# A change to a kernel

A Trainium2 kernel in Tile. Each change is traced through the code before it is run; then its result is given, and at the end why.

## The inputs

From the reference program:

~~~python
D_MODEL = 1024
BATCH = 1
SEQ = 1024
DEPTH = 2
DEC_BATCH = 8
DEC_SEQ = 1
PAST_LEN = 4096
PAGE_SIZE = 128
N_META = 16
N_A_LAYERS = DEPTH // 2
N_B_LAYERS = DEPTH - N_A_LAYERS
NORM_EPS = 1e-6
GDN_HEADS = 8
GDN_DK = 128
GDN_DV = 128
GDN_CONV = 4
GDN_CHUNK = 64
GDN_KEY = GDN_HEADS * GDN_DK
GDN_VAL = GDN_HEADS * GDN_DV
GDN_QKV = 2 * GDN_KEY + GDN_VAL
GDN_IN = GDN_QKV + GDN_VAL + 2 * GDN_HEADS
MLA_HEADS = 8
MLA_Q_LORA = 384
MLA_KV_LORA = 256
MLA_NOPE = 128
MLA_ROPE = 64
MLA_V = 128
MLA_SCALE = 1.0 / math.sqrt(MLA_NOPE + MLA_ROPE)
ROPE_THETA = 10000.0
Q_BLOCK = 128
D_FF = 2816
FFN_CONV = 3
kernel_name = 'yoco_gdn_mla_convffn_step'
~~~

The reference program's inputs, by name, type and shape:

~~~text
x_prompt: float32 [1, 1024, 1024]
x_sample: float32 [8, 1, 1024]
state_delta_S: float32 [1, 8, 8, 128, 128]
state_delta_conv: float32 [1, 8, 3, 3072]
state_ffn_conv: float32 [2, 8, 2, 5632]
cache_kv_latent: float32 [320, 128, 256]
cache_k_rope: float32 [320, 128, 64]
page_table: int32 [8, 32]
meta_tokens: float32 [16, 1024]
a_norm_pre: float32 [1, 1024]
a_norm_post: float32 [1, 1024]
a_w_in: float32 [1, 1024, 4112]
a_conv_w: float32 [1, 4, 3072]
a_log: float32 [1, 8]
a_dt_bias: float32 [1, 8]
a_out_norm: float32 [1, 128]
a_w_out: float32 [1, 1024, 1024]
kv_norm: float32 [1024]
kv_w_a: float32 [1024, 320]
kv_a_norm: float32 [256]
kv_w_uk: float32 [256, 8, 128]
kv_w_uv: float32 [256, 8, 128]
b_norm_pre: float32 [1, 1024]
b_norm_post: float32 [1, 1024]
b_w_q_a: float32 [1, 1024, 384]
b_q_a_norm: float32 [1, 384]
b_w_q_b: float32 [1, 384, 1536]
b_w_out: float32 [1, 1024, 1024]
f_norm_pre: float32 [2, 1024]
f_norm_post: float32 [2, 1024]
f_w_up: float32 [2, 1024, 5632]
f_conv_w: float32 [2, 3, 5632]
f_conv_b: float32 [2, 5632]
f_w_down: float32 [2, 2816, 1024]
~~~

## The kernel

This version passes the check below. Parts that the changes do not touch are left out, as marked.

~~~python
import heapq
import math
from contextlib import ExitStack
import numpy as np
import concourse.bass as bass
import concourse.tile as tile
from concourse import mybir
from concourse._compat import with_exitstack
F32 = mybir.dt.float32
F32R = mybir.dt.float32r
I32 = mybir.dt.int32
AF = mybir.ActivationFunctionType
ALU = mybir.AluOpType
AX = mybir.AxisListType
PSUM = bass.MemoryType.PSUM
DRAM = bass.MemoryType.DRAM
P = 128
D = 1024
KT = D // P
NS = 8
NM = 16
SEQ = 1024
NP = NM + SEQ
T = NS + NP
CH = [(0, 280), (280, 384), (664, 384)]
ORD = (1, 2, 0)
BLK = [(0, 24)] + [(24 + 128 * i, 128) for i in range(8)]
EPS = 1e-6
H = 8
QKV = 3072
C = 116
NCK = 9
PADT = C * NCK
FF = 2816
NFT = FF // P
KVL = 256
ROPE = 64
QL = 384
PAST = 4096
PAGE = 128
CA = 0.4
CA0 = 0.65
CL = 1.25
RL = 0.65
TA = 1.1
TB = 2.0
TX = 1.0
TY = 1.7
LAG = 2
HA = 0.9
HB = 0.01
PTB = 4
SCALE = 1.0 / math.sqrt(192.0)
DKS = 128 ** -0.5
@with_exitstack
def tile_step(ctx: ExitStack, tc: tile.TileContext, I, O, stop=None):
    nc = tc.nc
    V, A, G, PE, SP = nc.vector, nc.scalar, nc.gpsimd, nc.tensor, nc.sync
    def bc(ap, shape):
        while len(ap.shape) < len(shape):
            ap = ap.unsqueeze(len(ap.shape))
        return ap.to_broadcast(shape)
    cp = ctx.enter_context(tc.tile_pool(name="const", bufs=1))
    xs_ = {}
# ... lines 65 to 75 stand in the diff
        xp = es.enter_context(tc.tile_pool(name="acc", bufs=1, side="right", reuse_waits="tile"))
        xs_["acc"] = es
        return [xp.tile([P, KT, n], F32, name=f"acc{c}") for c, (_, n) in enumerate(CH)]
    dp = ctx.enter_context(tc.tile_pool(name="scratch", bufs=1, space=DRAM))
    wg = ctx.enter_context(tc.tile_pool(name="w", bufs=2, side="right"))
    ug = ctx.enter_context(tc.tile_pool(name="u", bufs=3, side="right"))
    mg = ctx.enter_context(tc.tile_pool(name="mm", bufs=2, space=PSUM))
    def utile(nm):
        return ug.tile([P, 388], F32, tag="u", name=nm)
    def mtile(nm):
        return mg.tile([P, 512], F32, tag="mm", name=nm)
    epst = cp.tile([P, 1], F32, name="epst")
    G.memset(epst, EPS)
    def rsqrt(dst, src, scale, n=P):
        A.activation(dst, src, AF.Ln, bias=epst[:n], scale=scale)
        A.activation(dst, dst, AF.Exp, scale=-0.5)
    ident = cp.tile([P, P], F32, name="ident")
    SP.dma_start(ident, I["c_ident"])
    ones = cp.tile([P, P], F32, name="ones")
    G.memset(ones, 1.0)
    xh, xl = open_x("xa", ORD)
    x_d = dp.tile([P, KT, T], F32, name="x_d")
    RS = cp.tile([P, T], F32, name="RS")
    vec = cp.tile([P, 80], F32, name="vec")
    vcol = {}
    fcv = cp.tile([P, 2, 4, 2 * NFT], F32, name="fcv")
    acv = cp.tile([P, 96], F32, name="acv")
    def load_tokens(xt, bi):
        if bi == 0:
            SP.dma_start(xt[0:NS, :], I["x_sample"].rearrange("b o d -> (b o) d"))
            SP.dma_start(xt[NS:NS + NM, :], I["meta_tokens"])
        else:
            SP.dma_start(xt, I["x_prompt"][0, 128 * (bi - 1):128 * bi, :])
    def act_set():
        tc.keep_in_program_order(A.preload_act_table_set("natural_log_exp_and_others"))
    def silu(*ts):
        for t in ts:
            A.activation(t, t, AF.Silu)
        act_set()
    def vc(nm, k=0):
        return vec[:, vcol[nm] + k:vcol[nm] + k + 1]
    def wsplit(pool, st, kt, m, fold, tag, out=None):
        if fold is not None:
            fo = vec[:, vcol[fold]:vcol[fold] + kt]
            G.tensor_tensor(st, st, bc(fo, [P, kt, m]), op=ALU.mult)
        if out is None:
            hi = pool.tile([P, KT * P], F32R, tag=tag + "h", name="wh")
            lo = pool.tile([P, KT * P], F32R, tag=tag + "l", name="wl")
        else:
            hi, lo = out(), out()
        hi, lo = (t[:, :kt * m].rearrange("p (k m) -> p k m", k=kt) for t in (hi, lo))
        A.copy(hi, st)
        V.tensor_tensor(lo, st, hi, op=ALU.subtract)
        return hi, lo
    def wprep(pool, src, kt, m, fold=None, tag="w", out=None):
        st = pool.tile([P, KT * P], F32, tag=tag + "s", name="ws", bufs=1)[:, :kt * m].rearrange("p (k m) -> p k m", k=kt)
# ... lines 132 to 139 left out
    def prep(n):
        if n < len(tiles) and n not in prepped:
            h, ti = tiles[n]
            col = 1024 * ti + P * h
            prepped[n] = wprep(wg, I["a_w_in"][0, :, col:col + P].rearrange("(k p) m -> p k m", p=P), KT, P, fold="a_pre")
    A.preload_act_table_set("natural_log_exp_and_others")
    with tc.tile_pool(name="init", bufs=2, reuse_waits="tile") as ip, \
            tc.tile_pool(name="initps", bufs=2, space=PSUM, reuse_waits="tile") as ipp:
        rows = ip.tile([P, P], F32, name="rows", bufs=1)
        arow = ip.tile([96, P], F32, name="arow", bufs=1)
        def params(spec, conv):
            r0 = r = 8 if len(vcol) else 0
            for nm, ap, k in spec:
                A.dma_start(rows[r:r + k, :], ap.rearrange("(k p) -> k p", p=P))
                vcol[nm] = r
# ... lines 155 to 158 left out
            PE.transpose(pt[:, 0, :r], rows[:r, :], ident[:r, :r])
            V.tensor_copy(vec[:, r0:r], pt[:, 0, r0:r])
            if conv:
                PE.transpose(pt[:, 1, :96], arow, ident[:96, :96])
                V.tensor_copy(acv, pt[:, 1, :96])
        for bi, (t0, n) in enumerate(BLK):
            xt = ip.tile([P, D], F32, name="xt", bufs=4)
            load_tokens(xt, bi)
            if bi == 1:
                params([("a_pre", I["a_norm_pre"][0], 8)], False)
                prep(0)
            elif bi == 2:
                prep(1)
            elif bi == 8:
# ... lines 173 to 179 left out
            sqt = ip.tile([P, D], F32, name="sqt", bufs=1)
            ss = ip.tile([P, 1], F32, name="ss")
            A.activation(sqt[:n], xt[:n], AF.Square, accum_out=ss[:n])
            rsqrt(ss[:n], ss[:n], 1.0 / D, n)
            V.tensor_scalar(xt[:n], xt[:n], ss[:n], None, op0=ALU.mult)
            c = [i for i, (a, m) in enumerate(CH) if a <= t0 < a + m][0]
            o = t0 - CH[c][0]
            for hf in range(2):
                px = ipp.tile([P, 4, P], F32, name="px", bufs=4)
                for k in range(4):
                    PE.transpose(px[:, k, :n], xt[:n, (4 * hf + k) * P:(4 * hf + k + 1) * P], ident[:n, :n])
                (V.tensor_copy if hf and bi % 2 else A.copy)(xh[c][:, 4 * hf:4 * hf + 4, o:o + n], px[:, :, :n])
                V.tensor_tensor(xl[c][:, 4 * hf:4 * hf + 4, o:o + n], px[:, :, :n],
                                xh[c][:, 4 * hf:4 * hf + 4, o:o + n], op=ALU.subtract)
    def mm3(ps, wh, wl, ah, al, start, stop):
        PE.matmul(ps, wh, ah, start=start, stop=False)
        PE.matmul(ps, wh, al, start=False, stop=False)
        PE.matmul(ps, wl, ah, start=False, stop=stop)
    def proj(ps, wh, wl, c):
        for k in range(KT):
            mm3(ps, wh[:, k, :], wl[:, k, :], xh[c][:, k, :], xl[c][:, k, :], k == 0, k == KT - 1)
    def stat(pp, aps, n, dst, dim):
        sm = utile("st_sum")
        for k, a in enumerate(aps):
            sq = utile("st_sq") if k else sm
            A.activation(sq[:, :n], a, AF.Square)
            if k:
                V.tensor_tensor(sm[:, :n], sm[:, :n], sq[:, :n], op=ALU.add)
        ps = pp("st_ps")
        PE.matmul(ps[:, :n], ones, sm[:, :n], start=True, stop=True)
        rsqrt(dst, ps[:, :n], 1.0 / dim)
    def boundary(pp, wide, c, wname, split=True, store=False, defer=False):
        t0, n = CH[c]
        a_ = acc[c]
        def pair(t):
            return t[:, :2 * n].rearrange("p (a b) -> p a b", a=2)
        def add_sq(sm, k):
            sq = wide("sq") if k else sm
            A.activation(pair(sq), a_[:, k:k + 2, :], AF.Square)
            if k:
                V.tensor_tensor(sm[:, :2 * n], sm[:, :2 * n], sq[:, :2 * n], op=ALU.add)
        def finish(sm, out, ahead):
            ps = pp("st_ps")
            with tc.high_priority(ahead):
                for j in range(2):
                    i = PE.matmul(ps[:, :n], ones, sm[:, j * n:j * n + n], start=(j == 0), stop=(j == 1))
                    if not ahead:
                        tc.keep_in_program_order(i)
            rsqrt(out, ps[:, :n], 1.0 / D)
        def residual(k):
            ts = wide("xr")
            ts = [(pair(ts[0]), slice(k, k + 2))] if len(ts) == 1 else [(t[:, :n], k + j) for j, t in enumerate(ts)]
            for t, ks in ts:
                SP.dma_start(t, x_d[:, ks, t0:t0 + n])
# ... lines 234 to 236 left out
        for k in range(0, KT, 2):
            add_sq(sm, k)
        finish(sm, r[:, :n], 2000)
        for k in range(0, KT, 2):
            res = residual(k)
            V.tensor_tensor(a_[:, k:k + 2, :], a_[:, k:k + 2, :], r[:, :n].unsqueeze(1).to_broadcast([P, 2, n]), op=ALU.mult)
            for j in range(2):
                V.scalar_tensor_tensor(a_[:, k + j, :], a_[:, k + j, :], vc(wname, k + j), res[j],
                                       op0=ALU.mult, op1=ALU.add)
# ... lines 246 to 248 left out
        for k in range(0, KT, 2):
            A.copy(xh[c][:, k:k + 2, :], a_[:, k:k + 2, :])
            add_sq(sm, k)
            G.tensor_tensor(xl[c][:, k:k + 2, :], a_[:, k:k + 2, :], xh[c][:, k:k + 2, :], op=ALU.subtract)
            if store:
                SP.dma_start(x_d[:, k:k + 2, t0:t0 + n], a_[:, k:k + 2, :])
# ... lines 255 to 257 left out
    def outp(w, src_d, groups, pool, p0, p1, first=False, skip=0, ob=4):
        def span(c):
            t0, n = CH[c]
            return (t0, n, 0) if c else (t0 + skip, n - skip, skip)
        def prep(g):
            return [wprep(wg, w[P * h:P * h + P, :].rearrange("p (k m) -> p k m", m=P), KT, P, out=out) for h, out in g]
# ... lines 264 to 266 left out
        for gi, g in enumerate(groups):
            ws = nxt or prep(g)
            dq = (p1 - p0) * len(g) / tot
            for ci, c in enumerate(ORD):
                t0, n, s = span(c)
                yield q0 + dq * ci / 3.0
                hl = []
                for h, _ in g:
                    t = utile("of")
                    SP.dma_start(t[:, :n], src_d[h][:, t0:t0 + n])
                    oh, ol = (pool.tile([P, 384], F32R, tag="og" + x, name="og" + x, bufs=ob)[:, :n] for x in "hl")
                    A.copy(oh, t[:, :n])
                    V.tensor_tensor(ol, t[:, :n], oh, op=ALU.subtract)
                    hl.append((oh, ol))
                for m in range(KT):
                    yield q0 + dq * (8 * ci + m) / 24.0
                    ps = mtile("psop")
                    for i in range(len(g)):
                        mm3(ps[:, :n], ws[i][0][:, m, :], ws[i][1][:, m, :], hl[i][0], hl[i][1], i == 0, i == len(g) - 1)
                    a = acc[c][:, m, s:]
                    if first and gi == 0:
                        A.copy(a, ps[:, :n])
                    else:
                        V.tensor_tensor(a, a, ps[:, :n], op=ALU.add)
# ... lines 291 to 293 left out
    def dump(nm):
        with tc.tile_pool(name="dump", bufs=1) as pool:
            for c, (t0, n) in enumerate(CH):
                tt = pool.tile([P, KT, 384], F32, name="dumpt")
                V.tensor_tensor(tt[:, :, :n], xh[c], xl[c], op=ALU.add)
                SP.dma_start(O[nm][:, :, t0:t0 + n], tt[:, :, :n])
# ... lines 300 to 307 left out
    es = ExitStack()
    gp = es.enter_context(tc.tile_pool(name="gconst", bufs=1, reuse_waits="tile"))
    psA = es.enter_context(tc.tile_pool(name="gps", bufs=3, space=PSUM, reuse_waits="tile"))
    psS = es.enter_context(tc.tile_pool(name="gsq", bufs=2, space=PSUM, reuse_waits="tile"))
    psB = es.enter_context(tc.tile_pool(name="gso", bufs=1, space=PSUM, reuse_waits="tile"))
# ... lines 313 to 330 left out
    zp = es.enter_context(tc.tile_pool(name="gz", bufs=1, reuse_waits="tile"))
    hp = es.enter_context(tc.tile_pool(name="ghead", bufs=1, reuse_waits="tile"))
    rp = es.enter_context(tc.tile_pool(name="ggrp", bufs=2, reuse_waits="tile"))
    for g in range(6):
        srow = hp.tile([24, 512], F32, tag="Kh", name="srow", bufs=2)
        SP.dma_start(srow, I["state_delta_conv"][0, :, :, 512 * g:512 * g + 512].rearrange("s r c -> (s r) c"))
        ps = psA.tile([P, 512], F32, tag="g", name="psst")
        for j in range(4):
            PE.transpose(ps[:, 24 * j:24 * j + 24], srow[:, P * j:P * j + P], ident[:24, :24])
        V.tensor_copy(stT[:, 4 * g:4 * g + 4, :], ps[:, :96].rearrange("p (a b) -> p a b", b=24))
    SP.dma_start(O["s_delta_conv"][0, :, 0:2, :], I["state_delta_conv"][0, :, 1:3, :])
    def gates():
# ... lines 343 to 360 left out
        wh, wl = wprep(wg, I["a_w_in"][0, :, 4096:4112].rearrange("(k p) m -> p k m", p=P), KT, 16, fold="a_pre",
                       out=lambda: hp.tile([P, KT * 16], F32R, tag="E", name="wab", bufs=2))
        for c, (t0, n) in enumerate(CH):
            yield 0.25 + 0.15 * c
            ps = psA.tile([P, 512], F32, tag="g", name="psab")
            proj(ps[:16, :n], wh, wl, c)
            A.copy(abT[:, t0:t0 + n], ps[:16, :n])
        def softplus_g(g, x, tmp):
# ... lines 369 to 371 left out
            V.tensor_scalar(tmp, tmp, 1.0, None, op0=ALU.add)
            A.activation(tmp, tmp, AF.Ln)
            V.scalar_tensor_tensor(g, x, 0.0, tmp, op0=ALU.max, op1=ALU.add)
        yield 0.6
        gt = gtile(1)
        ps = psA.tile([P, NCK, 16], F32, tag="g", name="psabt")
        for k in range(NCK):
            PE.transpose(ps[:C, k, :], abT[:, NS + C * k:NS + C * k + C], ident[:16, :16])
        ps8 = psA.tile([P, 16], F32, tag="g", name="psab8")
        PE.transpose(ps8[:NS, :], abT[:, 0:NS], ident[:16, :16])
        xa = gtile(2)
        tmp = gtile(3)
        V.tensor_tensor(xa, ps[:C, :, 0:8], dtb[:C].unsqueeze(1).to_broadcast([C, NCK, H]), op=ALU.add)
        softplus_g(gt, xa, tmp)
        V.tensor_tensor(gt, gt, nea[:C].unsqueeze(1).to_broadcast([C, NCK, H]), op=ALU.mult)
        V.tensor_tensor(gt, gt, gmask, op=ALU.mult)
        x8 = part(304, NS, H)
        t8 = part(312, NS, H)
        V.tensor_tensor(x8, ps8[:NS, 0:8], dtb[:NS], op=ALU.add)
# ... lines 391 to 400 left out
        PE.matmul(ps1[:C], ones[:C, :C], gt, start=True, stop=True)
# ... lines 402 to 404 left out
        for t, x in ((bt, ps[:C, :, 8:16]), (be8, ps8[:NS, 8:16])):
            A.activation(t, x, AF.Exp, scale=-1.0)
            V.tensor_scalar(t, t, 1.0, None, op0=ALU.add)
            V.reciprocal(t, t)
        V.tensor_scalar(nbt, bt, -1.0, None, op0=ALU.mult)
        ps = psA.tile([P, C], F32, tag="g", name="psgct")
        PE.transpose(ps[:NCK * H, :], gc.rearrange("c k h -> c (k h)"), ident[:C, :C])
# ... lines 412 to 414 left out
    def late_params():
        for l in range(2):
            for j in range(4):
# ... lines 418 to 422 left out
                PE.transpose(pt, frow, ident[:2 * NFT, :2 * NFT])
                V.tensor_copy(fcv[:, l, j, :], pt)
    live = {}
    def inproj(n0, n1, p0, p1):
# ... lines 427 to 429 left out
        for i, (n, c) in enumerate(units):
# ... lines 431 to 433 left out
            t0, m = CH[c]
# ... lines 435 to 448 left out
            wh, wl, y, last = live[n]
            ps = mtile("psu")
            proj(ps[:, :m], wh, wl, c)
            if c == 0:
                prep(n + 1)
            if ti == 3:
                A.copy(y[:, t0:t0 + m], ps[:, :m])
# ... lines 456 to 460 left out
            if c == 0:
# ... lines 462 to 465 left out
                A.copy(u[:, 35:35 + m - NS], ps[:, NS:m])
                G.tensor_copy(cs[:, ti, 0:8], us[:, :, 3])
                L, o = 32 + m - NS, 0
            else:
                G.tensor_copy(u[:, 0:3], last)
                A.copy(u[:, 3:3 + m], ps[:, :m])
                L, o = m, 24 + t0
            last = u[:, L:L + 3]
            live[n] = wh, wl, y, last
            if c == 2:
                G.tensor_copy(cs[:, ti, 8:11], last)
            A.activation(y[:, o:o + L], u[:, 0:L], AF.Copy, scale=acv[:, tl:tl + 1])
            for j in range(1, 4):
                V.scalar_tensor_tensor(y[:, o:o + L], u[:, j:j + L], acv[:, 24 * j + tl:24 * j + tl + 1], y[:, o:o + L],
                                       op0=ALU.mult, op1=ALU.add)
# ... lines 481 to 485 left out
    def sum_sq(dst, ps, g):
        sq = rp.tile([C, P], F32, tag="sq", name="sq")
        for i in range(3):
            A.activation(sq, ps[:C, i, :], AF.Square, accum_out=dst[:, 3 * g + i:3 * g + i + 1])
    def chunks(h, p0, p1):
# ... lines 491 to 496 left out
        U = hp.tile([C, NCK, C], F32, tag="U", name="U", bufs=2)
# ... lines 498 to 536 left out
        for b, (b0, b1) in enumerate(BB):
            SP.dma_start(u4[b, :b1 - b0, :, :b1 - b0], U[b0:b1, :, b0:b1])
# ... lines 539 to 545 left out
        for g in range(3):
# ... lines 547 to 549 left out
            for i in range(3):
                PE.transpose(ps[:C, i, :], ck(qt, 3 * g + i), ident)
# ... lines 552 to 560 left out
        rsqrt(frq, ssq, 1.0, C)
        V.tensor_scalar(frq, frq, DKS, None, op0=ALU.mult)
        V.tensor_tensor(frq2, frq, frq, op=ALU.mult)
        yield pos(0.45)
        ps = psA.tile([P, 3, P], F32, tag="g", name="pscs")
        for ti in range(3):
            PE.transpose(ps[:11, ti, :], hd["cs"][:, ti, :], ident)
        csT = rp.tile([11, 3, P], F32, tag="qkv8", name="csT")
        A.copy(csT, ps[:11])
        SP.dma_start(O["s_delta_conv"][0, :, 2, :].rearrange("s (t c) -> s t c", t=3)[:, :, P * h:P * h + P], csT[0:8])
        SP.dma_start(O["p_delta_conv"][0, 0].rearrange("s (t c) -> s t c", t=3)[:, :, P * h:P * h + P], csT[8:11])
        ps = psA.tile([P, 3, P], F32, tag="g", name="psq8")
        for i, t in enumerate((qt, kt, vt)):
            PE.transpose(ps[:NS, i, :], t[:, 0:29:4], ident)
        qkv8 = hd["qkv8"] = rp.tile([NS, 3, P], F32, tag="qkv8", name="qkv8")
        A.copy(qkv8, ps[:NS])
# ... lines 577 to 588 left out
        for b, (b0, b1) in enumerate(BB):
            SP.dma_start(X[b0:b1, :, b0:b1], x4[b, :b1 - b0, :, :b1 - b0])
# ... lines 591 to 596 left out
        for g in range(3):
# ... lines 598 to 604 left out
            A.copy(R[g][32:64, :, 0:32], psr[g][32:64, :, 0:32])
            A.copy(R[g][96:C, :, 0:32], psr[g][96:C, :, 0:32])
# ... lines 607 to 619 left out
        for g in range(3):
            ps = psA.tile([P, 3, P], F32, tag="g", name="psv")
            for i in range(3):
                PE.transpose(ps[:C, i, :], ck(vt, 3 * g + i), ident)
            A.copy(Vt[:, 3 * g:3 * g + 3, :], ps[:C])
        for g in range(3):
# ... lines 626 to 630 left out
            A.copy(R[g][64:C], psr[g][64:C])
# ... lines 632 to 640 left out
        for g in range(3):
# ... lines 642 to 653 left out
            A.copy(wT[:, gs, :], ps)
    def recur(h, p0, p1):
# ... lines 656 to 663 left out
        for g in range(3):
            gs = slice(3 * g, 3 * g + 3)
            pso = psB.tile([P, 3, P], F32, tag="o", name="pso")
            for i in range(3):
# ... lines 668 to 671 left out
                else:
# ... lines 673 to 676 left out
                    V.scalar_tensor_tensor(vn, p1_[:C, :], nbt[:, k, h:h + 1], uB[:, k, :], op0=ALU.mult, op1=ALU.add)
# ... lines 678 to 681 left out
                if S is None:
                    A.copy(Sn, p2)
                else:
                    V.scalar_tensor_tensor(Sn, S, egl[:, k:k + 1], p2, op0=ALU.mult, op1=ALU.add)
# ... lines 686 to 688 left out
            for i in range(3):
                A.activation(sq, pso[:C, i, :], AF.Square, accum_out=f[:, i:i + 1])
            V.tensor_tensor(f, f, frq2[:, gs], op=ALU.mult)
            rsqrt(f, f, 1.0 / P, C)
# ... lines 693 to 696 left out
            for i in range(3):
                PE.transpose(ps[:, C * i:C * i + C], on[:, i, :], ident[:C, :C])
# ... lines 699 to 701 left out
            V.scalar_tensor_tensor(og[:, :n], ps[:, :n], vc("a_out"), hd["z"][:, o0:o0 + n], op0=ALU.mult, op1=ALU.mult)
            SP.dma_start(og_d[h][:, o0:o0 + n], og[:, :n])
        SP.dma_start(O["p_delta_S"][0, 0, h], S)
# ... lines 705 to 707 left out
        for i in range(2):
            A.activation(sq[:, i, :], qkv8[:, i, :], AF.Square, accum_out=s2[:, i:i + 1])
        rsqrt(s2, s2, 1.0, NS)
# ... lines 711 to 713 left out
        ps = psB.tile([P, 2, NS], F32, tag="o", name="ps8t")
        for i in range(2):
            PE.transpose(ps[:, i, :], qkv8[:, i, :], ident[:NS, :NS])
# ... lines 717 to 723 left out
        V.scalar_tensor_tensor(vn, p8[0:NS, :], neg8[:, h:h + 1], qkv8[:, 2, :], op0=ALU.mult, op1=ALU.add)
# ... lines 725 to 730 left out
        A.activation(o8, p8[32:32 + NS, :], AF.Copy)
# ... lines 732 to 734 left out
        V.tensor_reduce(qk, sq[:, 0, :], axis=AX.X, op=ALU.add)
        V.scalar_tensor_tensor(o8, vn, qk, o8, op0=ALU.mult, op1=ALU.add)
        A.activation(sq[:, 0, :], o8, AF.Square, accum_out=qk)
        rsqrt(qk, qk, 1.0 / P, NS)
        V.tensor_scalar(o8, o8, qk, None, op0=ALU.mult)
        yield pos(0.85)
        ps = psB.tile([P, NS], F32, tag="o", name="pso8")
        PE.transpose(ps, o8, ident[:NS, :NS])
        og8 = rp.tile([P, NS], F32, tag="og8", name="og8")
        V.scalar_tensor_tensor(og8, ps, vc("a_out"), hd["z"][:, 0:NS], op0=ALU.mult, op1=ALU.mult)
        SP.dma_start(og_d[h][:, 0:NS], og8)
        for s in range(NS):
# ... lines 747 to 749 left out
            V.scalar_tensor_tensor(Ss[:, s, :], Ss[:, s, :], egB[:, s, h:h + 1], vr[:, s, :], op0=ALU.mult, op1=ALU.add)
        SP.dma_start(O["s_delta_S"][0, :, h].rearrange("s k v -> k s v"), Ss)
    def merge(*streams):
        q = []
        for i, g in enumerate(streams):
# ... lines 755 to 762 left out
    def tail_a(p0, p1):
        nonlocal acc, ogp
        yield p0
        xs_["es"].close()
        acc = open_acc()
        ogp = esr.enter_context(tc.tile_pool(name="ogt", bufs=4, side="right", reuse_waits="tile"))
        yield from outp(w, og_d, (((0, None), (1, None)), ((2, wxt), (3, wxt))), ogp, p0, p1, True)
    def wxt():
        return ogp.tile([P, D], F32R, tag="wx", name="wx", bufs=4)
# ... lines 772 to 774 left out
    def tail_b(p0, p1):
        for bi, (t0, n) in enumerate(BLK):
            yield p0 + (p1 - p0) * bi / 9
            xt = hp.tile([P, D], F32, tag="U", name="xt", bufs=2)
            load_tokens(xt, bi)
            for k0 in range(0, KT, 3):
                q = min(3, KT - k0)
                px = psA.tile([P, 3, P], F32, tag="g", name="pxr")
                for k in range(q):
                    PE.transpose(px[:, k, :n], xt[:n, (k0 + k) * P:(k0 + k + 1) * P], ident[:n, :n])
                xo = rp.tile([P, 3, P], F32, tag="KG", name="xo")
                A.copy(xo[:, :q, :n], px[:, :q, :n])
                SP.dma_start(x_d[:, k0:k0 + q, t0:t0 + n], xo[:, :q, :n])
    acc = ogp = None
# ... lines 789 to 798 left out
    if stop == "og":
        esr.close()
        xs_["acc"].close()
        es.close()
        for h in range(H):
            SP.dma_start(O["dbg"][h], og_d[h])
# ... lines 805 to 807 left out
    es.close()
    xh, xl = open_x("xf")
    def boundaries(wname):
        with ExitStack() as es:
            bp = es.enter_context(tc.tile_pool(name="bnd", bufs=1, reuse_waits="tile"))
            xp = es.enter_context(tc.tile_pool(name="bxr", bufs=2, reuse_waits="tile"))
            stp = es.enter_context(tc.tile_pool(name="bst", bufs=2, space=PSUM, reuse_waits="tile"))
            def wide(nm):
                if nm == "xr":
                    return [xp.tile([P, 768], F32, tag=nm, name=nm)]
                return bp.tile([P, 768], F32, tag=nm, name=nm, bufs=1 if nm[1].isdigit() else 2)
            for c in ORD:
                boundary(lambda nm: stp.tile([P, 512], F32, tag="st", name=nm), wide, c, wname, store=True)
    boundaries("a_post")
    if stop == "xa":
        dump("dbg")
        xs_["es"].close()
        xs_["acc"].close()
        return
    def ffn(l, last):
        GR = 2
        NG = NFT // GR
        with ExitStack() as es:
            def pool(nm, bufs, **kw):
                return es.enter_context(tc.tile_pool(name=nm, bufs=bufs, reuse_waits="tile", **kw))
# ... lines 833 to 836 left out
            sp = pool("fs", 2)
            dnp = pool("fdn", 4, space=PSUM)
            stp = pool("fst", 2, space=PSUM)
            LW = 24 + NP
            stT = fp.tile([P, 2 * NFT, 16], F32, name="fstT")
            for g in range(0, 2 * NFT, 8):
# ... lines 843 to 845 left out
                ps = stp.tile([P, 512], F32, tag="tr", name="fpst")
                for j in range(q):
                    PE.transpose(ps[:, 16 * j:16 * j + 16], srow[:, P * j:P * j + P], ident[:16, :16])
                V.tensor_copy(stT[:, g:g + q, :], ps[:, :16 * q].rearrange("p (a b) -> p a b", b=16))
            SP.dma_start(O["s_ffn_conv"][l, :, 0, :], I["state_ffn_conv"][l, :, 1, :])
            def up_begin(tl):
                wh, wl = wprep(wg, I["f_w_up"][l, :, P * tl:P * tl + P].rearrange("(k p) m -> p k m", p=P), KT, P,
# ... lines 853 to 857 left out
                return wh, wl, u, us
            def up_mm(st, c, first=False):
                wh, wl, u, us = st
                t0, n = CH[c]
                ps = mtile("fps")
                proj(ps[:, :n], wh, wl, c)
                if first and c:
                    a = u[:, 18 + t0:18 + t0 + n]
                    A.copy(a, ps[:, :n])
# ... lines 867 to 873 left out
            def up_end(st, tl, cs, slot):
                wh, wl, u, us = st
# ... lines 876 to 878 left out
                A.activation(y, u[:, 0:LW], AF.Identity, scale=fcv[:, l, 0, tl:tl + 1], bias=fcv[:, l, 3, tl:tl + 1])
                for j in range(1, 3):
                    V.scalar_tensor_tensor(y, u[:, j:j + LW], fcv[:, l, j, tl:tl + 1], y, op0=ALU.mult, op1=ALU.add)
                return y
            def up_pair(i, cs, j, first=False):
                if first:
                    sg, sv = up_begin(i), up_begin(NFT + i)
                    for c in ORD[:2]:
                        for st in (sg, sv):
                            up_mm(st, c, True)
                    for st in (sg, sv):
                        up_mm(st, ORD[2])
# ... lines 891 to 900 left out
                    for c in range(3):
                        up_mm(sv, c)
                yv = up_end(sv, NFT + i, cs, GR + j)
                V.tensor_tensor(yg, yg, yv, op=ALU.mult)
                gh = gp.tile([P, T], F32R, tag="gh", name="gh")
                gl = gp.tile([P, T], F32R, tag="gl", name="gl")
                ysm = yg[:, 0:22:3]
                A.copy(gh[:, 0:NS], ysm)
                A.copy(gh[:, NS:], yg[:, 24:])
                sub = V if i == NFT - 1 else G
                sub.tensor_tensor(gl[:, 0:NS], ysm, gh[:, 0:NS], op=ALU.subtract)
                sub.tensor_tensor(gl[:, NS:], yg[:, 24:], gh[:, NS:], op=ALU.subtract)
                return gh, gl
            def rows_out(g, cs):
                ps = stp.tile([P, 2 * GR, P], F32, tag="tr", name="frow")
                for j in range(2 * GR):
                    PE.transpose(ps[:10, j, :], cs[:, j, :], ident)
                ro = sp.tile([10, 2, GR * P], F32, tag="ro", name="fro", bufs=1)
                A.copy(ro, ps[:10].rearrange("p (a b) c -> p a (b c)", a=2))
                col = GR * P * g
                SP.dma_start(O["s_ffn_conv"][l, :, 1, :].rearrange("s (a c) -> s a c", a=2)[:, :, col:col + GR * P], ro[0:8])
                SP.dma_start(O["p_ffn_conv"][l, 0].rearrange("s (a c) -> s a c", a=2)[:, :, col:col + GR * P], ro[8:10])
            def down_weights(i, end):
                st = dwp.tile([P, D], F32, tag="ds", name="ds", bufs=1)
                SP.dma_start(st, I["f_w_down"][l, P * i:P * i + P, :])
                if end:
                    o = D * (i % GR)
                    dh, dl = (x[0].rearrange("p k n -> p (k n)")[:, o:o + D] for x in (xh, xl))
                else:
                    dh = dwp.tile([P, D], F32R, tag="dh", name="dh")
                    dl = dwp.tile([P, D], F32R, tag="dl", name="dl")
                A.copy(dh, st)
                V.tensor_tensor(dl, st, dh, op=ALU.subtract)
                return dh, dl
            def down(first, parts, order):
                for c, m in order:
                    t0, n = CH[c]
                    ps = dnp.tile([P, 384], F32, tag="dn", name="fdn")
                    for j, ((gh, gl), (dh, dl)) in enumerate(parts):
                        mm3(ps[:, :n], dh[:, P * m:P * m + P], dl[:, P * m:P * m + P], gh[:, t0:t0 + n], gl[:, t0:t0 + n],
                            j == 0, j == len(parts) - 1)
                    if first:
                        A.copy(acc[c][:, m, :], ps[:, :n])
                        continue
                    with tc.high_priority(300):
                        V.tensor_tensor(acc[c][:, m, :], acc[c][:, m, :], ps[:, :n], op=ALU.add)
            nxr = [0]
            def wide_f(nm):
                if nm == "xr":
                    nxr[0] += 1
                    if nxr[0] % 2:
                        return [dwp.tile([P, D], F32, tag="ds", name=nm, bufs=1)]
                    return [utile(nm), utile(nm)]
# ... lines 954 to 959 stand in the diff
                parts = [up_pair(GR * g + j, cs, j, g + j == 0) for j in range(GR)]
                rows_out(g, cs)
                end = g == NG - 1
                if prev and not end:
                    down(g == 1, prev, [(c, m) for c in ORD for m in range(KT)])
                    prev = []
# ... lines 966 to 971 stand in the diff
                late.append(boundary(lambda nm: stp.tile([P, 512], F32, tag="tr", name=nm), wide_f, c, f"f_post{l}", not last, not last,
                                     True))
                if last:
                    t0, n = CH[c]
                    for bi, (b0, bn) in enumerate(BLK):
                        if not t0 <= b0 < t0 + n:
                            continue
                        yt = wg.tile([P, D], F32, tag="wl" if bi % 2 else "wh", name="yt")
                        for hf in range(2):
                            ps = stp.tile([P, 512], F32, tag="tr", name="fyt")
                            for k in range(4):
                                PE.transpose(ps[:bn, P * k:P * k + P], acc[c][:, 4 * hf + k, b0 - t0:b0 - t0 + bn], ident)
                            A.copy(yt[:bn, 512 * hf:512 * hf + 512], ps[:bn])
                        if bi == 0:
                            SP.dma_start(O["y_sample"].rearrange("b o d -> (b o) d"), yt[0:NS, :D])
                        else:
                            SP.dma_start(O["y_prompt"][0, 128 * (bi - 1):128 * bi, :], yt[:, :D])
            for f in late:
                if f:
                    f()
    ffn(0, False)
    if stop == "xf":
        dump("dbg")
        xs_["es"].close()
        xs_["acc"].close()
        return
    es = ExitStack()
    ukr = es.enter_context(tc.tile_pool(name="mlas", bufs=1, reuse_waits="tile"))
    ql = ukr.tile([P, 2, NS, 32], F32, name="ql")
    qr_s = ukr.tile([P, NS, 32], F32, name="qr_s")
    G.memset(ql, 0.0)
    G.memset(qr_s, 0.0)
    cTs = ukr.tile([P, 2, NS], F32, name="cTs")
    krTs = ukr.tile([P, NS], F32, name="krTs")
    c_new = ukr.tile([NS, KVL], F32, name="c_new")
    pgt = ukr.tile([P, NS], I32, name="pgt")
    for r in range(4):
        SP.dma_start(pgt[32 * r:32 * r + 32, :], I["page_table"].rearrange("b j -> j b"))
    rq = ukr.tile([P, 6], F32, name="rq")
    SP.dma_start(rq, I["c_rq"])
    idx = ukr.tile([P, 4, NS], I32, name="idx")
    idr = ukr.tile([P, 2, NS], I32, name="idr")
    for g in range(4):
        V.tensor_scalar(idx[:, g, :], pgt, 16.0, rq[:, g:g + 1], op0=ALU.mult, op1=ALU.add)
    for g in range(2):
        V.tensor_scalar(idr[:, g, :], pgt, 8.0, rq[:, 4 + g:5 + g], op0=ALU.mult, op1=ALU.add)
    emp = ExitStack()
    mp = emp.enter_context(tc.tile_pool(name="mla", bufs=1, reuse_waits="tile"))
    cTh = mp.tile([P, 2, T], F32R, name="cTh")
    cTl = mp.tile([P, 2, T], F32R, name="cTl")
    qah = mp.tile([P, 3, T], F32R, name="qah")
    qal = mp.tile([P, 3, T], F32R, name="qal")
    RQ = mp.tile([P, T], F32, name="RQ")
    cosq = mp.tile([P, T], F32, name="cosq")
# ... lines 1026 to 1030 left out
    def rope(u, t0, n, tmp=utile):
# ... lines 1032 to 1036 left out
        V.tensor_tensor(u, u, sw[:, :n], op=ALU.add)
    with ExitStack() as e2:
        trp = e2.enter_context(tc.tile_pool(name="kvtr", bufs=3, space=PSUM, reuse_waits="tile"))
        stp = e2.enter_context(tc.tile_pool(name="kvst", bufs=2, space=PSUM, reuse_waits="tile"))
        def kst(nm):
            return stp.tile([P, 512], F32, tag="st", name=nm)
        wkv = I["kv_w_a"].rearrange("(k p) m -> p k m", p=P)
        def lat_begin(j):
            if j == 2:
                st = wg.tile([P, KT * P], F32, tag="ws", name="ws", bufs=1).rearrange("p (k m) -> p k m", k=KT)
                for d_ in range(2):
                    SP.dma_start(st[:, :, 64 * d_:64 * d_ + 64], wkv[:, :, KVL:])
                return wsplit(wg, st, KT, P, "kv", "w")
            src = wkv[:, :, P * j:P * j + P] if j < 2 else \
                I["b_w_q_a"][0].rearrange("(k p) m -> p k m", p=P)[:, :, P * (j - 3):P * (j - 3) + P]
            return wprep(wg, src, KT, P, fold="kv" if j < 2 else "b_pre")
        def lat_mm(w, j, c):
            t0, n = CH[c]
            ps = mtile("latps")
            proj(ps[:, :n], w[0], w[1], c)
            a = acc[c][:, j, :]
            if j < 2:
                A.copy(a, ps[:, :n])
# ... lines 1060 to 1062 left out
        def lat_kv(c):
            t0, n = CH[c]
            r = utile("rkv")
            stat(kst, [acc[c][:, m, :] for m in range(2)], n, r[:, :n], KVL)
            for m in range(2):
                a = acc[c][:, m, :]
                V.scalar_tensor_tensor(a, a, vc("kv_a", m), r[:, :n], op0=ALU.mult, op1=ALU.mult)
            A.copy(cTh[:, :, t0:t0 + n], acc[c][:, 0:2, :])
            G.tensor_tensor(cTl[:, :, t0:t0 + n], acc[c][:, 0:2, :], cTh[:, :, t0:t0 + n], op=ALU.subtract)
            if c == 0:
                V.tensor_copy(cTs, acc[0][:, 0:2, 0:NS])
        def lat_kr(c):
            t0, n = CH[c]
            a = acc[c][:, 2, :]
            rope(a, t0, n)
            A.copy(kTh[:, t0:t0 + n], a)
            V.tensor_tensor(kTl[:, t0:t0 + n], a, kTh[:, t0:t0 + n], op=ALU.subtract)
            if c == 0:
                V.tensor_copy(krTs, acc[0][:, 2, 0:NS])
        def lat_qa(c):
            t0, n = CH[c]
            stat(kst, [acc[c][:, 3 + m, :] for m in range(3)], n, RQ[:, t0:t0 + n], QL)
            for m in range(3):
                a = acc[c][:, 3 + m, :]
                A.activation(qah[:, m, t0:t0 + n], a, AF.Copy, scale=vc("b_qa", m))
                V.scalar_tensor_tensor(qal[:, m, t0:t0 + n], a, vc("b_qa", m), qah[:, m, t0:t0 + n], op0=ALU.mult, op1=ALU.subtract)
        w0, w1 = lat_begin(0), lat_begin(1)
        for c in ORD[:2]:
            lat_mm(w0, 0, c)
            lat_mm(w1, 1, c)
        lat_mm(w0, 0, ORD[2])
        lat_mm(w1, 1, ORD[2])
        for j in range(2, 6):
            w = lat_begin(j)
            for c in ORD:
# ... lines 1098 to 1104 left out
        for bi, (t0, n) in enumerate(BLK):
            c = [i for i, (a, m) in enumerate(CH) if a <= t0 < a + m][0]
            o = t0 - CH[c][0]
            pt = trp.tile([P, 3 * P], F32, tag="tr", name="kvt")
            for k in range(3):
                PE.transpose(pt[:n, P * k:P * k + P], acc[c][:, k, o:o + n], ident)
            tk = utile("tk")
            A.copy(tk[:n, :KVL + ROPE], pt[:n, :KVL + ROPE])
            if bi == 0:
                V.tensor_copy(c_new, tk[0:NS, :KVL])
                SP.dma_start(O["s_kv_latent"].rearrange("b o r -> (b o) r"), tk[0:NS, :KVL])
                SP.dma_start(O["s_k_rope"].rearrange("b o r -> (b o) r"), tk[0:NS, KVL:KVL + ROPE])
            a = NS if bi == 0 else 0
            SP.dma_start(O["p_kv_latent"][0, t0 + a - NS:t0 + n - NS, :], tk[a:n, :KVL])
            SP.dma_start(O["p_k_rope"][0, t0 + a - NS:t0 + n - NS, :], tk[a:n, KVL:KVL + ROPE])
    xs_["es"].close()
    xs_["acc"].close()
    with ExitStack() as e2:
        ap = e2.enter_context(tc.tile_pool(name="at", bufs=2, reuse_waits="tile"))
        sp = e2.enter_context(tc.tile_pool(name="ats", bufs=3, reuse_waits="tile"))
# ... lines 1125 to 1128 left out
        def atile(nm):
            return sp.tile([P, 384], F32, tag=nm, name=nm, bufs=3 if nm == "qu" else 2)
# ... lines 1131 to 1134 left out
        def heads_in(h, p0, p1):
# ... lines 1136 to 1138 left out
            def weights():
                st = wg.tile([P, KT * P], F32, tag="ws", name="ws", bufs=1).rearrange("p (k m) -> p k m", k=KT)
# ... lines 1141 to 1147 left out
                hd["w"] = wsplit(wg, st[:, :nk, :], nk, P, None, "w")
                pt = mtile("ukt")
                for k in range(2):
                    PE.transpose(pt[:, P * k:P * k + P], st[:, 3 + k, :], ident)
                hd["ukT"] = sp.tile([P, 256], F32, tag="ukT", name="ukT", bufs=2)
                A.copy(hd["ukT"], pt[:, :256])
# ... lines 1154 to 1160 left out
            def q_mm(k0, c):
                t0, n = CH[c]
                wh, wl = hd["w"]
                ps = mtile("qps")
                for k in range(3):
                    mm3(ps[:, :n], wh[:, k0 + k, :], wl[:, k0 + k, :], qah[:, k, t0:t0 + n], qal[:, k, t0:t0 + n], k == 0, k == 2)
# ... lines 1167 to 1169 left out
            def q_nope(c):
                u, t0, n = q_mm(0, c)
                A.copy(hd["qnh"][:, t0:t0 + n], u)
                G.tensor_tensor(hd["qnl"][:, t0:t0 + n], u, hd["qnh"][:, t0:t0 + n], op=ALU.subtract)
                if c == 0:
                    pq = mtile("pq")
# ... lines 1176 to 1178 left out
            def q_rope(c):
                u, t0, n = q_mm(5, c)
                rope(u, t0, n, atile)
                for j in range(2):
                    qr = at[h + j]["qr"]
                    a, b = slice(64 * j, 64 * j + 64), slice(64 - 64 * j, 128 - 64 * j)
                    A.copy(qr[a, t0:t0 + n], u[a])
# ... lines 1186 to 1189 left out
            def keys(c):
                t0, n = CH[c]
                wh, wl = hd["w"]
                ps = mtile("knps")
                for k in range(2):
                    mm3(ps[:, :n], wh[:, 3 + k, :], wl[:, 3 + k, :], cTh[:, k, t0:t0 + n], cTl[:, k, t0:t0 + n], k == 0, k == 1)
                A.copy(hd["knh"][:, t0:t0 + n], ps[:, :n])
                V.tensor_tensor(hd["knl"][:, t0:t0 + n], ps[:, :n], hd["knh"][:, t0:t0 + n], op=ALU.subtract)
            def v_weights():
                uh, ul = wprep(wg, wuv[:, :, 256 * (h // 2):256 * (h // 2) + 256], 2, 256)
# ... lines 1200 to 1202 left out
            def vals(kb):
# ... lines 1204 to 1206 left out
                ps = mtile("vps")
# ... lines 1208 to 1211 left out
                A.copy(hd["vt"][:n, kb, :], ps[:n, :256])
# ... lines 1213 to 1218 left out
            tot, acc = sum(u[0] for u in units), 0.0
            for cost, f in units:
                yield p0 + (p1 - p0) * acc / tot
                f()
                acc += cost
        def attend():
            ot = {}
            def scores(h, i):
# ... lines 1227 to 1234 left out
                if step * npc < nk:
                    a = step * npc
                    pcs.append((a, nk - a, mtile("scx")[:nq, :nk - a]))
                for a, n, ps in pcs:
# ... lines 1239 to 1243 left out
                    if d0 < a + n:
                        m0 = d0 - C * i
                        V.tensor_tensor(ps[:, d0 - a:n], ps[:, d0 - a:n], cmask[:nq, m0:m0 + n - (d0 - a)], op=ALU.add)
                mx = sp.tile([C, 2], F32, tag="mx", name="mx")
                ls = sp.tile([C, 2], F32, tag="ls", name="ls")
# ... lines 1249 to 1254 left out
                pp = sp.tile([C, NP], F32, tag="P", name="P")
                A.activation(pp[:nq, :step * npc].rearrange("p (a b) -> p a b", a=npc), main, AF.Exp, bias=mx[:nq, 0:1], scale=SCALE,
                             accum_out=ls[:nq, 0:1])
                if len(pcs) > npc:
                    a, n, ps = pcs[-1]
                    A.activation(pp[:nq, a:a + n], ps, AF.Exp, bias=mx[:nq, 0:1], scale=SCALE, accum_out=ls[:nq, 1:2])
                    V.tensor_tensor(ls[:nq, 0:1], ls[:nq, 0:1], ls[:nq, 1:2], op=ALU.add)
# ... lines 1262 to 1264 left out
            def mix(h, i, k4, st):
# ... lines 1266 to 1268 left out
                pt = mtile("ptr")[:, :4 * C].rearrange("p (a b) -> p a b", a=4)
                pT = sp.tile([C, 4, C], F32, tag="pT", name="pT", bufs=PTB)
                for j, kb in enumerate(kbs):
                    kk = min(C, nk - C * kb)
                    PE.transpose(pt[:kk, j, :nq], pp[:nq, C * kb:C * kb + kk], ident[:nq, :nq])
                kk = min(C, nk - C * kbs[-1])
                nf = len(kbs) if kk == C else len(kbs) - 1
                if nf:
                    A.copy(pT[:, :nf, :nq], pt[:C, :nf, :nq])
                if nf < len(kbs):
                    A.copy(pT[:kk, nf, :nq], pt[:kk, nf, :nq])
                def product():
# ... lines 1281 to 1283 left out
                    for j, kb in enumerate(kbs):
# ... lines 1285 to 1298 left out
            prev = None
            for g in range(H * NCK + 1):
# ... lines 1301 to 1304 left out
                if prev is not None:
                    h, i = divmod(g - 1, NCK)
                    for k4 in range(0, i + 1, 4):
                        yield a + b * (0.5 + 0.5 * k4 / (i + 1))
                        queue.append(mix(h, i, k4, prev))
                        if len(queue) > LAG:
                            queue.pop(0)()
                prev = cur
# ... lines 1313 to 1316 left out
    acc = open_acc()
    with ExitStack() as e2:
        dc = e2.enter_context(tc.tile_pool(name="dc", bufs=1, reuse_waits="tile"))
        krp = e2.enter_context(tc.tile_pool(name="dkr", bufs=2, reuse_waits="tile"))
        cpg = e2.enter_context(tc.tile_pool(name="dcp", bufs=4, reuse_waits="tile"))
        ogp = e2.enter_context(tc.tile_pool(name="ogt", bufs=8, reuse_waits="tile"))
        sp = e2.enter_context(tc.tile_pool(name="ds", bufs=2, reuse_waits="tile"))
# ... lines 1324 to 1331 left out
        def dtr(nm):
            return trp.tile([P, 512], F32, tag="tr", name=nm)
        def cache_unit(b, gp):
# ... lines 1335 to 1342 left out
            for gg in range(2):
                pt = dtr("dkt")
                for i in range(4):
                    PE.transpose(pt[:, P * i:P * i + P], krt[:, P * (4 * gg + i):P * (4 * gg + i) + P], ident)
                V.tensor_copy(krT[:, gg, :], pt)
            cT = []
            for k in range(2):
                yield
                t = sp.tile([P, 4, 512], F32, tag="cT", name="cT")
                cT.append(t)
                for gg in range(2):
                    for hf in range(2):
                        pt = dtr("dct_")
                        for i in range(4):
                            o = (2 * i + hf) * KVL + P * k
                            PE.transpose(pt[:, P * i:P * i + P], cg[gg][:, o:o + P], ident)
                        if hf:
                            V.tensor_copy(t[:, 2 * gg + hf, :], pt)
                        else:
                            A.copy(t[:, 2 * gg + hf, :], pt)
            yield
            sc = scp.tile([P, 512], F32, tag="sc", name="dscr")
            for k in (0, 2, 1):
                for j in range(4):
# ... lines 1367 to 1369 left out
                    else:
                        hf = 64 * (j % 2)
                        PE.matmul(o, qr_s[hf:hf + 64, b, :], krT[hf:hf + 64, j // 2, :], start=False, stop=False,
                                  tile_position=(hf, 32 * j))
            yield
            mx = MX[:, b:b + 1] if gp == 0 else sp.tile([P, 1], F32, tag="mx", name="dmx")
            ls = LS[:, b:b + 1] if gp == 0 else sp.tile([P, 1], F32, tag="ls", name="dls")
            V.tensor_reduce(mx, sc, axis=AX.X, op=ALU.max)
            nb = sp.tile([P, 1], F32, tag="nb", name="nb")
            V.tensor_scalar(nb, mx, -SCALE, None, op0=ALU.mult)
            p = sp.tile([P, 512], F32, tag="p", name="p")
            A.activation(p, sc, AF.Exp, bias=nb, scale=SCALE, accum_out=ls)
            pT = sp.tile([P, 4, P], F32, tag="dpT", name="dpT")
            pt = dtr("dpt")
            for i in range(4):
                PE.transpose(pt[:, P * i:P * i + P], p[:, P * i:P * i + P], ident)
            A.copy(pT, pt.rearrange("p (a b) -> p a b", a=4))
# ... lines 1387 to 1395 left out
            w2 = sp.tile([P, 2], F32, tag="w2", name="w2")
            nm = sp.tile([P, 1], F32, tag="nm", name="nm")
            V.tensor_tensor(nm, MX[:, b:b + 1], mx, op=ALU.max)
# ... lines 1399 to 1410 left out
        def join(p0, p1):
# ... lines 1412 to 1476 left out
            yt = dc.tile([P, KVL], F32, name="ys")
# ... lines 1478 to 1538 left out
def kernel(**inputs):
# ... lines 1540 to 1544 left out
    I, O, feed = {}, {}, {}
    for n, a in arrays.items():
        feed[f"in_{n}_dram"] = a
        I[n] = nc.dram_tensor(f"in_{n}_dram", a.shape, mybir.dt.from_np(a.dtype), kind="ExternalInput").ap()
    for n, shape in _OUTS:
        O[n] = nc.dram_tensor(f"out_{n}_dram", shape, F32, kind="ExternalOutput").ap()
# ... lines 1551 to 1554 left out
~~~

## The check

Each version is built for the chip and then run in the instruction-level simulator with its race detector on. The run must end, and the outputs must be finite and agree with the reference within bounds. A version can fail by a data race, a semaphore race, a deadlock, NaN or inf, wrong values, a read of memory that it has not written, or a refusal by the build. The simulator fills memory that was never written with NaN and refuses most reads of bytes that still belong to an earlier tile. Tile gives a tile its slot at its first write; tiles of one tag take their slots in the order in which the code first writes them, while other ready work may be reordered; a deadlock over slots is found when the kernel is built.

## Change 1, to the kernel above

~~~diff
--- before.py
+++ after.py
@@ -65,11 +65,11 @@
     def open_x(nm, order=(0, 2, 1)):
         es = ExitStack()
         xp = es.enter_context(tc.tile_pool(name=nm, bufs=1, side="right", reuse_waits="tile"))
-        xs_["es"] = es
+        xs_["es"], xs_["pool"] = es, xp
         hl = {}
         for c in order:
             for x in "hl":
-                hl[x, c] = xp.tile([P, KT, CH[c][1]], F32R, name=f"{nm}{x}{c}")
+                hl[x, c] = xp.tile([P, KT, CH[c][1]], F32R, tag=f"{nm}{x}{c}", name=f"{nm}{x}{c}")
         return [hl["h", c] for c in range(3)], [hl["l", c] for c in range(3)]
     def open_acc():
         es = ExitStack()
@@ -954,6 +954,45 @@
                 if nm == "s1" and not late:
                     return dwp.tile([P, 768], F32, tag="s1", name=nm, bufs=1)
                 return fup.tile([P, LW], F32, tag="u", name=nm) if nm == "sq" else fup.tile([P, LW], F32, tag="y" + nm[1], name=nm, bufs=1)
+            def last_chunk(prev, c):
+                t0, n = CH[c]
+                blks = [(bi, b0 - t0, bn) for bi, (b0, bn) in enumerate(BLK) if t0 <= b0 < t0 + n]
+                xt, yts = [], []
+                xc = xs_["pool"].tile([P, KT, 384], F32, tag="xbh1", name="xc")
+                SP.dma_start(xc[:, :, :n], x_d[:, :, t0:t0 + n])
+                xrow = xs_["pool"].tile([P, 3, D], F32, tag="xbl1", name="xrow")
+                for i, (bi, o, bn) in enumerate(blks):
+                    for hf in range(2):
+                        ps = stp.tile([P, 512], F32, tag="tr", name="fxt")
+                        for k in range(4):
+                            PE.transpose(ps[:bn, P * k:P * k + P], xc[:, 4 * hf + k, o:o + bn], ident)
+                        A.copy(xrow[:bn, i, 512 * hf:512 * hf + 512], ps[:bn])
+                aw = xs_["pool"].tile([P, KT, 384], F32, tag="xbh2", name="aw")
+                sqs = xs_["pool"].tile([P, KT, 384], F32, tag="xbl2", name="sqs")
+                a_ = acc[c]
+                for m in range(KT):
+                    down(False, prev, [(c, m)])
+                    A.activation(sqs[:, m, :n], a_[:, m, :], AF.Square)
+                    A.activation(aw[:, m, :n], a_[:, m, :], AF.Copy, scale=vc(f"f_post{l}", m))
+                    if m:
+                        V.tensor_tensor(sqs[:, 0, :n], sqs[:, 0, :n], sqs[:, m, :n], op=ALU.add)
+                rc = sp.tile([P, 4], F32, tag="rc", name="rc", bufs=1)
+                ps = mtile("st_c")
+                for i, (bi, o, bn) in enumerate(blks):
+                    PE.matmul(ps[:, i:i + 1], sqs[:, 0, o:o + P], ones[:, 0:1], start=True, stop=True)
+                rsqrt(rc[:, 0:3], ps[:, 0:3], 1.0 / D)
+                for i, (bi, o, bn) in enumerate(blks):
+                    yt = wg.tile([P, D], F32, tag="wl" if i % 2 else "wh", name="yt")
+                    for hf in range(2):
+                        ps = dnp.tile([P, 512], F32, tag="dn", name="fyt")
+                        for k in range(4):
+                            PE.transpose(ps[:bn, P * k:P * k + P], aw[:, 4 * hf + k, o:o + bn], ident)
+                        V.scalar_tensor_tensor(yt[:bn, 512 * hf:512 * hf + 512], ps[:bn], rc[:bn, i:i + 1],
+                                               xrow[:bn, i, 512 * hf:512 * hf + 512], op0=ALU.mult, op1=ALU.add)
+                        if bi == 0:
+                            SP.dma_start(O["y_sample"].rearrange("b o d -> (b o) d")[:, 512 * hf:512 * hf + 512], yt[0:NS, 512 * hf:512 * hf + 512])
+                        else:
+                            SP.dma_start(O["y_prompt"][0, 128 * (bi - 1):128 * bi, 512 * hf:512 * hf + 512], yt[:, 512 * hf:512 * hf + 512])
             prev, late = [], []
             for g in range(NG):
                 cs = sp.tile([P, 2 * GR, 10], F32, tag="cs", name="fcs")
@@ -966,6 +1005,9 @@
                 dw = [down_weights(GR * g + j, end) for j in range(GR)]
                 prev = prev + list(zip(parts, dw))
             for c in ORD:
+                if last and c == ORD[2]:
+                    last_chunk(prev, c)
+                    break
                 down(False, prev, [(c, m) for m in range(KT)])
                 if len(late) == 2 and not last:
                     late.pop(0)()
~~~

### Trace

1. The hunks in order.
- `open_x`: stores the pool as `xs_["pool"]` and gives each tile an explicit tag equal to its name.
- `last_chunk`: four tiles on tags `xbh1`, `xbl1`, `xbh2`, `xbl2`; PSUM tags `tr`, `dn` (now also at 512 columns) and `mm`; a new tag `rc` in `sp`; `yt` on `wh`/`wl`; reads `x_d`, `acc[c]`, `ones`, `ident`; writes `y_sample` and `y_prompt`.
- Final loop: for `last and c == ORD[2]`, `last_chunk` runs and the loop breaks.

2. Which chunk and blocks? `ORD = (1, 2, 0)`, so c = 0 with t0 = 0 and n = 280. Block starts below 280 are 0 (24 tokens), 24 (128) and 152 (128); the next start is 280, which is excluded. So `blks` is (0, 0, 24), (1, 24, 128), (2, 152, 128), with 152 + 128 = 280. Three entries fit `xrow[P, 3, D]` and `rc[:, 0:3]`.

3. Do the reused tags fit? The old tiles for chunks 1 and 2 are [128, 8, 384] F32R, 12288 bytes per partition. `xc`, `aw` and `sqs` are 8·384·4 = 12288, and `xrow` is 3·1024·4 = 12288. The slots do not grow, provided that the pool open in the last FFN has the prefix `xb`; that `open_x` call is among the lines left out. `xs_["pool"]` is set with `xs_["es"]`, so it is the newest pool.

4. Does anything still need the four old tiles? Their last printed readers are the `proj` calls in `up_mm`, all issued by `up_pair` in the group loop before `for c in ORD`. The end group's down weights go into `x[0]` of `xh` and `xl`, the chunk 0 tiles (8·280 = 2240 columns, 2·1024 = 2048 used). Tags `xbh0` and `xbl0` are not taken, so the weights of group 10 survive through the `down` calls of `last_chunk`.
Could `boundary` of chunks 1 or 2 write `xh[c]` later? It is called with `split` = `not last`, False here; the exit lines are left out, but those calls are issued before `last_chunk`. A deferred function, if any, would be issued at `for f in late`; the printed deferral serves the second statistic, which a call with no split does not need. Tile frees a slot after all accessors of the old tile, so `xc` waits on the final matmuls.

5. Is `xc` filled with the right residual? `SP.dma_start(xc[:, :, :n], x_d[:, :, t0:t0 + n])` covers all eight k and 280 columns. `boundary` with `store=True` writes `x_d[:, k:k + 2, t0:t0 + n]` for every k pair; `residual` used the same region for chunk 0 before the change. `x_d` is a pool tile, so the load is ordered after the store. The last FFN passes `store` False, so nothing overwrites it. Transposes read columns o to o + bn, at most 280, all written.

6. The residual rows. For each block and hf, four transposes fill `ps[:bn, 0:512]`, 2048 bytes, one bank, and `A.copy` moves exactly `[:bn]` to `xrow[:bn, i, half]`. Feature index (4·hf + k)·128 matches 512·hf + 128·k. The later read has the same `[:bn, i, half]`, so block 0's unwritten rows 24 to 127 are never touched.

7. The loop over m. At m = 0, `down(False, prev, [(0, 0)])` accumulates the four parts of groups 9 and 10: group 9 stayed in `prev` because `if prev and not end` was false at g = 10. The add updates `acc[0][:, 0, :]`, then Square writes `sqs[:, 0, :280]` and Copy with a [P,1] scale writes `aw[:, 0, :280]`. At m = 4 the fifth slice is squared and added to slice 0; at m = 7 the last. The high priority inside `down` cannot pass a tracked dependency: each Square reads the slice that the add wrote. Slice 0 ends as the sum over eight tiles, and slices 1 to 7 are each written before their add.

8. The statistic. `PE.matmul(ps[:, i:i + 1], sqs[:, 0, o:o + P], ones[:, 0:1], ...)` gives out[M, 1] = sum over partitions for token o + M. Ranges are 0–128, 24–152 and 152–280, all within 280. Block 0 computes rows 24 to 127 of other tokens, finite and unused. Does the second `start=True` destroy column 0? As the Trainium skill's PSUM page states, such a matmul clears the written-bits of the bank and not data, and each column is a finished single-matmul group, so the values stand. Operands are SBUF F32, the output is PSUM F32; no rule in the skill limits a one-column moving operand.

9. `rsqrt(rc[:, 0:3], ps[:, 0:3], 1.0 / D)` reads three written columns, using Ln and Exp from the preloaded set. Square and Copy do not need another anchor function. `rc` is 16 bytes of data per partition, so growth is tiny.

10. PSUM budget: `mm` 2 + `dn` 4 + `tr` 2 = 8 banks. Widening `dn` from 384 to 512 goes from 1536 to 2048 bytes, still one bank, so no bank is added.

11. The output arithmetic. Block i's row r holds `aw` for token o + r after transposition, its scale is `rc[r, i]` for the same token, and the residual is x for that token. (acc·w)·r + x equals the old (acc·r)·w + x up to rounding. The VectorE operation has one PSUM tensor, one SBUF tensor and an SBUF scalar pointer, all from partition 0, within the one-PSUM-input rule of the PSUM page.

12. Output tiles. `yt` takes `wh`, `wl`, `wh`; each slot is 1024·4 bytes, matching KT·P F32R. i = 0 writes rows 0–23 and the DMA reads 0–7; i = 1, 2 write 128 rows. Each half is stored after its own write, and the second half writes disjoint columns. Rows for bi = 1, 2 are 0–127 and 128–255 of `y_prompt`; chunks 1 and 2 still cover bi 3–8. Every output row is written once.

13. A slot cycle? `xc` and `xrow` wait only on finished up-projection readers; `aw` and `sqs` likewise. `tr` tiles end with their copy to `xrow`. `dn` tiles of the output follow the `down` tiles, each freed by an add. The `mm` tile is freed by Ln, and `yt` slots by output DMAs. No holder of a slot waits for a later tile of the same tag.

14. Forecast: no fault follows from the printed lines. The riskiest access is the overwrite of the `xb` activation slots while the FFN still uses that pool; the weights' placement in `x[0]` and the release after the last `proj` close it. What remains is the unprinted pool prefix and a build refusal over an unusual shape.

Verdict before the run: it passes the check (chance of passing: 84 in 100).

### Result

The version passed the check. It also gave the right result on a Trainium2 chip.

## Why change 1 passed

A near version read memory that it had not written, or went out of bounds:

~~~text
RuntimeError: Attempt to read data for psum tensor st_c_32544 (id: 2295) accessed memory that's potentially conflicting with
  - fps_31895 (line 86, id: 2248)
~~~

From that version to this one:

~~~diff
--- before.py
+++ after.py
@@ -980,5 +980,5 @@
                 ps = mtile("st_c")
                 for i, (bi, o, bn) in enumerate(blks):
-                    PE.matmul(ps[:bn, i:i + 1], sqs[:, 0, o:o + bn], ones[:, 0:1], start=True, stop=True)
+                    PE.matmul(ps[:, i:i + 1], sqs[:, 0, o:o + P], ones[:, 0:1], start=True, stop=True)
                 rsqrt(rc[:, 0:3], ps[:, 0:3], 1.0 / D)
                 for i, (bi, o, bn) in enumerate(blks):
~~~

The statistic is the place most easily broken. `rsqrt(rc[:, 0:3], ps[:, 0:3], 1.0 / D)` takes `ps[:, 0:3]`, so it reads all 128 partitions of three columns of the `mtile("st_c")` bank (the default `n=P` only sizes the bias `epst[:n]` to match). Block 0 has only 24 tokens. In the near version `ps[:bn, i:i + 1]` with `bn` = 24 wrote rows 0–23 of column 0, and rows 24–127 kept what an earlier `mm` tile had left. The message names exactly that: reading `st_c_32544` met bytes of `fps_31895`, the `up_mm` tile of the same tag. The message does not give the column; column 0 is the only one with unwritten rows.

Here `ps[:, i:i + 1]` with `sqs[:, 0, o:o + P]` writes all 128 rows for every block: tokens 0–127, 24–151 and 152–279, all inside the 280 written columns. Rows 24–127 of `rc[:, 0]` hold other tokens' factors and are unused, since the output reads `rc[:bn, i:i + 1]`.

The rule comes from the check and the message: for most reads, this one of `ps[:, 0:3]` among them, every byte read must have been written under the current tile. The four reused `xb` tags hold because the last printed `proj` readers are issued earlier and the final down weights sit in `x[0]`, chunk 0.

The trace in hindsight. The forecast was right. Step 8 decided it: "all within 280" and three full columns; step 9's "reads three written columns" closes the read that failed in the near version, though step 8 calls rows 24 to 127 only "finite and unused" and does not say that `rsqrt` reads them. Steps 3 and 4 rested on left-out lines: the `xb` prefix of the `open_x` call and the exit lines of `boundary`. The run shows that neither doubt led to a fault in this build, though it does not print those lines. It also settles step 14's doubt over an unusual shape, such as the one-column moving operand of step 8: build, simulator and chip run accepted it.

To carry over. When matmuls fill columns of one PSUM tile for blocks of unequal height and one later instruction reads all partitions, check that each matmul's output covers every partition that the read takes.
